# A change to a kernel

A Trainium2 kernel in Tile. Each change is traced through the code before it is run; then its result is given, and at the end why.

## The inputs

From the reference program:

~~~python
D_MODEL = 2048
BATCH = 1
SEQ = 256
DEPTH = 1
A_W = D_MODEL // 2
A_GROUPS = 8
A_GW = A_W // A_GROUPS
CHUNK = 128
B_W = D_MODEL // 2
HY_ORDER = 2
HY_EMB = 33
HY_FW = 64
HY_MIN_DECAY = -math.log(1e-2) / 1.5
HY_MAX_DECAY = -math.log(1e-2) / 0.3
C_N = 64
C_W = D_MODEL // 2
C_H = C_W // C_N
W_LORA = 48
A_LORA = 48
V_LORA = 32
G_LORA = 128
N_DIR = 2
N_BRANCH = 3
C_IN = 3 * C_W + G_LORA + N_DIR * W_LORA + N_DIR * A_LORA
N_IN = 2 * A_W + 3 * B_W + C_IN + N_BRANCH * D_MODEL
D_FF = -(-8 * D_MODEL // (3 * 256)) * 256
RMS_EPS = 1e-6
LN_EPS = 1e-5
GN_EPS = 64e-5
kernel_name = 'hybrid_gmlp_hyena_rwkv7_bidir_encoder'
_first_inputs = setup_inputs
_narrow_inputs = setup_inputs
~~~

The reference program's inputs, by name, type and shape:

~~~text
x: float32 [1, 256, 2048]
norm_mix_g: float32 [1, 2048]
w_in: float32 [1, 2048, 14656]
gm_ln_g: float32 [1, 1024]
gm_ln_b: float32 [1, 1024]
gm_ws: float32 [1, 8, 128, 128]
gm_bs: float32 [1, 8, 128]
hy_conv_w: float32 [1, 3, 3072]
hy_conv_b: float32 [1, 3072]
hy_w1: float32 [1, 33, 64]
hy_b1: float32 [1, 64]
hy_w2: float32 [1, 64, 64]
hy_b2: float32 [1, 64]
hy_w3: float32 [1, 64, 64]
hy_b3: float32 [1, 64]
hy_w4: float32 [1, 64, 4096]
hy_freq: float32 [1, 64]
hy_log_decay: float32 [1, 2, 2, 1024]
hy_bias_d: float32 [1, 2, 1024]
rw_mu_prev: float32 [1, 3392]
rw_mu_next: float32 [1, 3392]
rw_w0: float32 [1, 2, 1024]
rw_w2: float32 [1, 2, 48, 1024]
rw_a0: float32 [1, 2, 1024]
rw_a2: float32 [1, 2, 48, 1024]
rw_v0: float32 [0, 1024]
rw_v1: float32 [0, 1024, 32]
rw_v2: float32 [0, 32, 1024]
rw_g2: float32 [1, 128, 1024]
rw_k_k: float32 [1, 1024]
rw_k_a: float32 [1, 1024]
rw_r_k: float32 [1, 16, 64]
rw_ln_g: float32 [1, 1024]
rw_ln_b: float32 [1, 1024]
w_branch_a: float32 [1, 1024, 2048]
w_branch_b: float32 [1, 1024, 2048]
w_branch_c: float32 [1, 1024, 2048]
w_out: float32 [1, 2048, 2048]
norm_ffn_g: float32 [1, 2048]
w_ffn_gate: float32 [1, 2048, 5632]
w_ffn_up: float32 [1, 2048, 5632]
w_ffn_down: float32 [1, 5632, 2048]
norm_final_g: float32 [2048]
~~~

## The kernel

This version passes the check below. Parts that the changes do not touch are left out, as marked.

~~~python
import math
from collections import deque
from contextlib import ExitStack
import numpy as np
import concourse.bass as bass
import concourse.tile as tile
from concourse import mybir
F32 = mybir.dt.float32
F32R = mybir.dt.float32r
I32 = mybir.dt.int32
AF = mybir.ActivationFunctionType
ALU = mybir.AluOpType
PSUM = bass.MemoryType.PSUM
P = 128
T = 256
D = 2048
KD = D // P
W = 1024
NJ = W // P
DFF = 5632
NF = DFF // P
CH = 64
NC_ = T // CH
DECAY_C = math.exp(-0.5)
RMS_EPS = 1e-6
LN_EPS = 1e-5
GN_EPS = 64e-5
KPIECE = 4
AHEAD = 3
LEN = {"conv": 9, "filter_mlp": 6, "filter_block": 14}
ROUND = 4.0
GC = 256
RS_MAGIC = float(0x5F1FFFF9)
RS_A = 2.38924456
RS_B = 0.703952253
VEC = [
# ... lines 37 to 42 left out
VOFF = {}
# ... lines 44 to 47 left out
NVEC = _o
CST = [("ident", 128), ("bones", 128), ("ones", 128)]
CSW = [("smask", 256), ("scanm", 257), ("omask", 32)]
CSE = [("unit", 128), ("negt", T)]
COFF = {}
# ... lines 53 to 57 left out
NCS = [sum(_w for _, _w in _l) for _l in (CST, CSW, CSE)]
def shape_constants():
    c = [np.zeros((P, n), np.float32) for n in NCS]
    def put(name, a):
        a = np.asarray(a, np.float32).reshape(P, -1)
        o, n, w = COFF[name]
        c[w][:, o:o + n] = a
# ... lines 65 to 77 left out
def linspace01():
    step = np.arange(T - 1, dtype=np.float32) * (np.float32(1) / np.float32(T - 1))
    return np.concatenate([step, np.ones(1, np.float32)])
def filter_features():
    t = linspace01()
    nb = 16
    step = np.arange(nb - 1, dtype=np.float32) / np.float32(nb - 1)
    lo, hi = np.float32(1e-4), np.float32(nb - 1)
    fr = np.concatenate([lo * (np.float32(1) - step) + hi * step, hi[None]]).astype(np.float32)
    ang = (np.float32(2.0 * math.pi / T) * np.arange(T, dtype=np.float32))[:, None] * fr[None, :]
    f = np.concatenate([t[:, None], np.cos(ang), -np.sin(ang)], 1).astype(np.float32)
    return np.ascontiguousarray(f.T)
def dft_tables():
    n = np.arange(T).reshape(P, 2, 1, 1)
    k = np.arange(P)
    th = np.pi * (2 * k + 1) * n / (2 * T)
    fwd = np.concatenate([np.cos(th), -np.sin(th)], 2)
    inv = (fwd / T).transpose(3, 2, 1, 0)
    return tuple(np.ascontiguousarray(a.reshape(P, 512), dtype=np.float32) for a in (fwd, inv))
def wtiles(w):
    k, n = w.shape
    return w.reshape(k // P, P, n // P, P).transpose(2, 1, 0, 3)
def halves(x):
    return x[:, :, 0, :], x[:, :, 1, :]
def cols(v):
    return np.asarray(v).reshape(-1, P).T
def layout(inp):
# ... lines 105 to 108 left out
    A, B, C, G = wi[:, :2 * W], wi[:, 2 * W:5 * W], wi[:, 5 * W:5 * W + 3392], wi[:, 5 * W + 3392:]
# ... lines 110 to 114 left out
    o["wc"] = np.concatenate([wtiles(lora), rkv], 0)
# ... lines 116 to 123 left out
    def mu(m):
        m = m[0]
        l4 = m[3072 + 128:].reshape(4, 48)
        l4 = np.concatenate([l4, np.zeros((4, 16), np.float32)], 1).reshape(-1)
        lo = cols(np.concatenate([m[3072:3200], l4]))
        return np.concatenate([lo, cols(m[:3072]).reshape(P, 3, NJ).transpose(0, 2, 1).reshape(P, 24)], 1)
    def b3(v):
        return cols(v).reshape(P, 3, NJ).transpose(0, 2, 1).reshape(P, 24)
# ... lines 132 to 141 left out
    def pad2(a):
        return np.concatenate([x for d in range(2) for x in (a[0, d], np.zeros((16, W), np.float32))], 0)
# ... lines 144 to 158 left out
class Build:
    def __init__(self, tc, t, out, stop=None, dbg=None):
        self.tc, self.nc, self.t, self.out = tc, tc.nc, t, out
        self.stop, self.dbg = stop, dbg or {}
        self.queue = []
        self.plan, self.ready = deque(), deque()
        self.pieces = self.pool_share = 0
        self.passed = set()
    def show(self, name, ap):
        if name in self.dbg:
            self.nc.sync.dma_start(self.dbg[name], ap)
    def vec(self, name, i, n=1):
        o = VOFF[name] + i
        return self.vecs[:, o:o + n]
    def cst(self, name, a=None, b=None):
        o, n, w = COFF[name]
        b = n if b is None else b
        return self.consts[w][:, o + (a or 0):o + b]
    def wsplit(self, ap):
        nc = self.nc
        nk, n = ap.shape[1], ap.shape[2]
        w = self.wp.tile([P, 128 * KPIECE], F32, tag="w", name="w", bufs=5)
        wh = self.wp.tile([P, 128 * KPIECE], F32R, tag="wh", name="wh", bufs=5)
        wl = self.wp.tile([P, 128 * KPIECE], F32R, tag="wl", name="wl", bufs=5)
# ... lines 183 to 191 left out
    def dense(self, ap, xh, xl, ps):
        mm = self.nc.tensor.matmul
        nk = ap.shape[1]
        for k0 in range(0, nk, KPIECE):
            k1 = min(nk, k0 + KPIECE)
            wh, wl = self.take(ap[:, k0:k1, :])
            for k in range(k0, k1):
                i = k - k0
                mm(ps, wh[:, i, :], xh[:, k, :], start=(k == 0), stop=False)
                mm(ps, wh[:, i, :], xl[:, k, :], start=False, stop=False)
                self.last = mm(ps, wl[:, i, :], xh[:, k, :], start=False, stop=(k == nk - 1))
                yield
    def dense_wide(self, ap, x, ps, whole=False):
        mm = self.nc.tensor.matmul
        nk = ap.shape[1]
        for k0 in range(0, nk, KPIECE):
            k1 = min(nk, k0 + KPIECE)
            wh, wl = self.take(ap[:, k0:k1, :])
            for k in range(k0, k1):
                i = k - k0
                xk = x(k)
                if whole:
                    mm(ps[:, :T], wh[:, i, :], xk[:, 0, :], start=(k == 0), stop=False)
                    mm(ps[:, :T], wh[:, i, :], xk[:, 1, :], start=False, stop=False)
                else:
                    mm(ps, wh[:, i, :], xk.rearrange("p a t -> p (a t)"), start=(k == 0), stop=False)
                mm(ps[:, :T], wl[:, i, :], xk[:, 0, :], start=False, stop=(k == nk - 1))
    def dense_sum(self, p, ap, x, ps):
        nk = ap.shape[1]
        mm = self.nc.tensor.matmul
        for k0 in range(0, nk, KPIECE):
            wh, wl = self.take(ap[:, k0:k0 + KPIECE, :])
            for k in range(k0, k0 + KPIECE):
                i = k - k0
                mm(ps, wh[:, i, :], x[:, k].rearrange("p a t -> p (a t)"), start=(k == 0), stop=False)
                mm(ps[:, :T], wl[:, i, :], x[:, k, 0, :], start=False, stop=(k == nk - 1))
                if k < nk - 1:
                    yield
        b = p.tile([P, T], F32, tag="wide", name="wide", bufs=2)
        self.nc.scalar.copy(b, ps[:, T:])
        self.nc.vector.tensor_tensor(ps[:, :T], ps[:, :T], b, ALU.add)
        yield
    def dense_all(self, *a):
        for _ in self.dense(*a):
            pass
    def take(self, ap):
        if not self.plan and not self.ready:
            return self.wsplit(ap)
        while self.plan and len(self.ready) <= 2:
            self.ready.append(self.wsplit(self.plan.popleft()))
        return self.ready.popleft()
    def feed(self, label, gen, aps):
        self.queue.append((label, gen))
        for ap in aps:
            self.plan.extend(ap[:, k:k + KPIECE, :] for k in range(0, ap.shape[1], KPIECE))
    def fill(self, n):
        while n > 0 and self.queue:
            try:
                next(self.queue[0][1])
                n -= 1
            except StopIteration:
                self.queue.pop(0)
    def need(self, label):
        n = 0
        while any(l == label for l, _ in self.queue):
            self.fill(1)
            n += 1
        return n
    def drain(self):
        while self.queue:
            self.fill(1)
    def pst(self, tag):
        return self.pp.tile([P, 512], F32, tag=tag, name=f"ps_{tag}")
    def split(self, h, l, src, scale=None):
        nc = self.nc
        nc.scalar.copy(h, src)
        nc.vector.tensor_tensor(l, src, h.bitcast(F32), ALU.subtract)
    def rsqrt_steps(self, x, w, v):
        E = self.nc.vector
        E.tensor_scalar(w.bitcast(I32), x.bitcast(I32), -0.5, RS_MAGIC, ALU.mult, ALU.add)
        E.tensor_tensor(v, w, w, ALU.mult)
        E.tensor_tensor(v, v, x, ALU.mult)
        E.scalar_tensor_tensor(w, v, -RS_A, w, ALU.add, ALU.mult)
        yield 1
        E.scalar_tensor_tensor(v, w, -0.5 * RS_B * RS_B, w, ALU.mult, ALU.mult)
        E.tensor_tensor(v, v, x, ALU.mult)
        E.scalar_tensor_tensor(w, v, 1.5, w, ALU.add, ALU.mult)
    def rsqrt(self, *a):
        for _ in self.rsqrt_steps(*a):
            pass
    def run(self):
        tc, nc = self.tc, self.nc
        pool = lambda n, **k: tc.tile_pool(name=n, bufs=1, reuse_waits="tile", **k)
        with ExitStack() as es:
            self.pp = es.enter_context(tc.tile_pool(name="pp", bufs=2, space=PSUM))
            self.cp = es.enter_context(tc.tile_pool(name="cp", bufs=1))
            self.wp = es.enter_context(tc.tile_pool(name="wp", bufs=2))
            self.vecs = self.cp.tile([P, NVEC], F32, name="vecs")
            self.consts = {0: self.cp.tile([P, NCS[0]], F32, name="consts")}
            self.dp = es.enter_context(tc.tile_pool(name="dp", bufs=1, space=bass.MemoryType.DRAM))
            right = ExitStack()
            with ExitStack() as left:
                self.hp = left.enter_context(pool("hp"))
                self.hw = self.hp.tile([P, KD, 2, T], F32R, name="hw")
                self.hh, self.hl = self.hw[:, :, 0, :], self.hw[:, :, 1, :]
                y = {}
                def ytiles(b, es, **k):
                    yp = es.enter_context(pool("y" + b, **k))
                    y[b] = yp.tile([P, NJ, 2, T], F32R, name=f"y{b}")
                with ExitStack() as ra:
                    ytiles("a", ra, side="right")
                    self.zp = ra.enter_context(pool("zp", side="right"))
                    self.z3 = self.zp.tile([P, T], F32R, name="z3")
                    self.consts[2] = self.zp.tile([P, NCS[2]], F32, name="econsts")
# ... lines 306 to 310 left out
                    self.macc = m.tile([P, KD, T], F32, name="macc")
# ... lines 312 to 326 left out
                mw = mp.tile([P, KD, 2, T], F32R, name="mw")
# ... lines 328 to 333 left out
    def shift_mix(self, out, ps, c0, cp, cn, bias=None):
        nc = self.nc
        nc.scalar.activation(out, ps, AF.Identity, bias=0.0 if bias is None else bias, scale=c0)
        nc.vector.scalar_tensor_tensor(out[:, 1:T], ps[:, 0:T - 1], cp, out[:, 1:T], ALU.mult, ALU.add)
        nc.vector.scalar_tensor_tensor(out[:, 0:T - 1], ps[:, 1:T], cn, out[:, 0:T - 1], ALU.mult, ALU.add)
    def rwkv(self, rp, ych, ycl, y):
        nc, tc = self.nc, self.tc
        t = self.t
        self.consts[1] = rp.tile([P, NCS[1]], F32, name="wconsts")
        nc.gpsimd.dma_start(self.consts[1], t["csw"])
        c0 = rp.tile([P, 27], F32, name="c0")
        nc.vector.tensor_tensor(c0, self.vec("mup", 0, 27), self.vec("mun", 0, 27), ALU.add)
        nc.vector.tensor_scalar(c0, c0, -1.0, 1.0, ALU.mult, ALU.add)
        hb = rp.tile([P, 32], F32, name="hb")
        nc.vector.tensor_scalar(hb, self.vec("w0", 0, 32), 0.5, None, ALU.mult)
        ka1, ka0, kks = [rp.tile([P, 8], F32, name=n) for n in ("ka1", "ka0", "kks")]
        nc.vector.tensor_scalar(ka1, self.vec("k_a", 0, 8), 0.5, None, ALU.mult)
        nc.vector.tensor_scalar(ka0, ka1, -1.0, 1.0, ALU.mult, ALU.add)
        nc.vector.tensor_scalar(kks, self.vec("k_k", 0, 8), 0.125 * RS_B, None, ALU.mult)
        R = dict(c0=c0, hb=hb, ka1=ka1, ka0=ka0, kks=kks, rp=rp)
        lo = rp.tile([P, 3, T], F32, name="lo")
        for i in range(3):
            ps = self.pst("dn")
            self.dense_all(t["wc"][i], self.hh, self.hl, ps[:, :T])
            self.shift_mix(lo[:, i, :], ps[:, :T], c0[:, i:i + 1], self.vec("mup", i), self.vec("mun", i))
        nc.scalar.activation(lo[:, 1, :], lo[:, 1, :], AF.Tanh)
        nc.scalar.activation(lo[:, 0, :], lo[:, 0, :], AF.Tanh, scale=0.5)
        nc.vector.tensor_scalar(lo[:, 0, :], lo[:, 0, :], 0.5, 0.5, ALU.mult, ALU.add)
        R["lo"] = lo
        R["sb"] = [rp.tile([P, 2, P], F32, name=f"sb{i}") for i in range(3)]
        R["ar"] = [rp.tile([P, 2, NC_, 3, CH], F32, name=f"ar{i}") for i in range(2)]
        R["xf"] = rp.tile([P, 2, NC_, P], F32, name="xf")
        for x in R["sb"] + R["ar"] + [R["xf"]]:
            nc.gpsimd.memset(x, 0.0)
        R["d2"] = [self.dp.tile([32, 2, 8, 2, 32], F32, name=f"d2{i}") for i in range(2)]
        none = rp.tile([P, 256], F32, name="none", tag="kd")
        nc.gpsimd.memset(none, 0.0)
        for x in R["d2"]:
            nc.gpsimd.dma_start(x.rearrange("a b c r e -> (a b c r e)").rearrange("(p f) -> p f", p=P), none)
        fronts = {}
        def front(j):
            rk = rp.tile([P, 2, T], F32, tag="rk2", name="rk2", bufs=2)
            v = rp.tile([P, T], F32, tag="v", name="v", bufs=3)
            fronts[j] = rk, v
            for i in (1, 2, 0):
                ps = self.pst("dn")
                c = 3 + 3 * j + i
                yield from self.dense(t["wc"][c], self.hh, self.hl, ps[:, :T])
                self.shift_mix(v if i == 2 else rk[:, i, :], ps[:, :T], c0[:, c:c + 1], self.vec("mup", c), self.vec("mun", c))
        front_weights = lambda j: [t["wc"][3 + 3 * j + i] for i in (1, 2, 0)]
        res, sts = {}, {}
        merges = iter(range(KD))
        def more():
            for n in merges:
                self.feed("m", self.merge_part(rp, n, 1, y, self.macc[:, n, :], False), (t["wgt"][n, 1], t["wbr"][n, 1]))
                return
        def preps():
            for j in range(NJ):
                self.need(f"c{j}")
                yield from self.wkv_prep(R, j, fronts[j], res)
                if j + 2 < NJ:
                    yield from self.after("v", j - 1)
                    self.feed(f"c{j + 2}", front(j + 2), front_weights(j + 2))
        def scores():
            for j in range(NJ):
                yield from self.after("prep", j)
                yield from self.after("chain", j - 2)
                yield from self.wkv_scores(R, j, res[j], sts)
        def inverses():
            for j in range(NJ):
                yield from self.after("blocks", j)
                yield from self.wkv_inverse(R, j, sts[j])
        def chains():
            for j in range(NJ):
                yield from self.after("inverse", j)
                yield from self.wkv_chain(R, j, res[j], sts.pop(j))
        def norms():
            for j in range(NJ):
                yield from self.after("chain", j)
                yield from self.wkv_norm(R, j, res.pop(j), ych, ycl)
# ... lines 414 to 424 left out
    def threads(self, live, more):
        active, credit, still = 1, 0.0, 0
        while live:
            steps = 0
            for g in list(live):
                with self.tc.issue_after(self.last.ins):
                    step = next(g, self)
                if step is self:
                    live.remove(g)
                elif step:
                    steps += 1
                    credit += ROUND / active
                    while credit >= 1:
# ... lines 438 to 440 left out
                        credit -= 1
            still = 0 if steps else still + 1
            assert still < 8
            active = max(1, steps)
    def weave(self, gens, steps, lead=0):
        live = [g if isinstance(g, tuple) else (0, g) for g in gens]
        total = sum(LEN[g.__name__] for _, g in live)
        self.fill(lead)
# ... lines 449 to 466 left out
    def wkv_prep(self, R, j, front, res):
        nc = self.nc
        rp = R["rp"]
        V, S, G = nc.vector, nc.scalar, nc.gpsimd
        tl = lambda sh, name, bufs=1: rp.tile([P] + sh, F32, tag=name, name=name, bufs=bufs)
        mult, add = ALU.mult, ALU.add
        rk2, v = front
        r, k = rk2[:, 0, :], rk2[:, 1, :]
        wa = rp.tile([P, 2, P], F32, tag="kd", name="wa")
# ... lines 476 to 479 left out
        cum = tl([2, T], "cum")
        sm = self.cst("scanm")
        pd = [self.pst("big") for _ in range(2)]
        for i in range(2):
            for d in range(2):
                rows = slice(64 * d, 64 * d + 64)
                nc.tensor.matmul(pd[d][:, i * T:(i + 1) * T], wa[rows, i, :],
                                 R["lo"][rows, 1 + i, :], start=True, stop=True, tile_position=(64 * d, 0))
        for d in range(2):
            ps = pd[d]
            tw = tl([T], "tw")
            for i, z in enumerate((tw, ta[:, d, :])):
                c = 16 * i + 8 * d + j
                S.activation(z, ps[:, i * T:(i + 1) * T], AF.Tanh, bias=R["hb"][:, c:c + 1], scale=0.5)
            V.tensor_scalar(tw, tw, 0.5, 0.5, mult, add)
            if d == 0:
                V.tensor_tensor_scan(cum[:, 0, :], sm[:, :T], tw, 0.0, mult, add)
            else:
                V.tensor_tensor_scan(cum[:, 1, ::-1], sm[:, T:0:-1], tw[:, ::-1], 0.0, mult, add)
            yield 1
        sq = tl([T], "sq")
        S.activation(sq, k, AF.Square, scale=self.vec("k_k", j))
        ps = self.pst("big")
        nc.tensor.matmul(ps[:, :T], self.cst("bones"), sq, start=True, stop=True)
        yield 1
        kk, rv = tl([T], "kk"), tl([T], "rk")
        V.tensor_scalar(sq, ps[:, :T], 1e-24 / 64.0, None, ALU.max)
        yield from self.rsqrt_steps(sq, kk, rv)
        V.scalar_tensor_tensor(kk, k, R["kks"][:, j:j + 1], kk, mult, mult)
        yield 1
        yield from self.after("chain", j - 2)
        E = tl([2, NC_, CH + 1], "E")
        G.memset(E[:, 0, :, 0:1], 1.0)
        G.memset(E[:, 1, :, CH:CH + 1], 1.0)
        cv = cum.rearrange("p d (c e) -> p d c e", e=CH)
        S.activation(E[:, 0, :, 1:], cv[:, 0], AF.Exp, scale=-DECAY_C)
        S.activation(E[:, 1, :, :CH], cv[:, 1], AF.Exp, scale=-DECAY_C)
        S.activation(cum, cum, AF.Exp, scale=DECAY_C)
        wc = tl([2, NC_], "wc", 2)
        G.tensor_scalar(wc[:, 0, :], E[:, 0, :, CH], 64.0, None, mult)
        G.tensor_copy(wc[:, 1, :], E[:, 1, :, 0])
        Einc = (E[:, 0, :, 1:], E[:, 1, :, :CH])
        Eexc = (E[:, 0, :, :CH], E[:, 1, :, 1:])
        yield from self.after("bk", j - 1)
        bk = tl([2, 2, 256], "bk")
        bkx = bk.rearrange("p d c (x e) -> p d c x e", e=CH)
        ar = R["ar"][j % 2]
        ara = ar.rearrange("p d (g c) x e -> p d g (c x e)", c=2)[:, :, :, CH:CH + 4 * CH].rearrange(
            "p d g (c f) -> p d g c f", c=2)[:, :, :, :, :CH]
        g4 = lambda z: z.rearrange("p (g c e) -> p g c e", c=2, e=CH)
        h4 = lambda z: z.rearrange("p (g c) e -> p g c e", c=2)
        q4 = lambda z: z.rearrange("p (c e) -> p c e", e=CH)
        q22 = lambda z: z.rearrange("p (c x e) -> p c x e", x=2, e=CH)
        kd = tl([2, T], "kd")
        for d in range(2):
            Ei = cum[:, d, :]
            V.tensor_scalar(kd[:, d, :], ta[:, d, :], R["ka1"][:, j:j + 1], R["ka0"][:, j:j + 1], mult, add)
            G.tensor_tensor(kd[:, d, :], kd[:, d, :], k, mult)
            V.scalar_tensor_tensor(ta[:, d, :], ta[:, d, :], 1.0, Ei, add, mult)
            V.scalar_tensor_tensor(bkx[:, d, :, 1:3, :], q22(ta[:, d, :]), -0.5, q22(kk), mult, mult)
            G.tensor_tensor(bkx[:, d, :, 0::3, :], q22(kd[:, d, :]), q22(Ei), mult)
            G.tensor_tensor(ara[:, d], g4(kk), h4(Eexc[d]), mult)
            V.tensor_tensor(ar[:, d, :, 2, :], q4(r), Einc[d], mult)
            yield 1
        res[j] = [v, wc, bk, ar]
        self.passed.add(("prep", j))
        yield from self.after("out", j - 2)
        rk = tl([T], "rk")
        G.tensor_tensor(rk, kd[:, 0, :], kd[:, 1, :], add)
        V.scalar_tensor_tensor(rk, r, self.vec("r_k", j), rk, mult, mult)
        ps = self.pst("big")
        nc.tensor.matmul(ps[:, :T], self.cst("bones"), rk, start=True, stop=True)
        bon = tl([T], "bon", 2)
        V.scalar_tensor_tensor(bon, ps[:, :T], 64.0, v, mult, mult)
        res[j] += bon, g2
        yield 1
    def after(self, what, j):
        while j >= 0 and (what, j) not in self.passed:
            yield 0
    def wkv_scores(self, R, j, pre, sts):
        nc = self.nc
        rp = R["rp"]
        V, S, G = nc.vector, nc.scalar, nc.gpsimd
        tl = lambda sh, name, bufs=1: rp.tile([P] + sh, F32, tag=name, name=name, bufs=bufs)
        mult, add = ALU.mult, ALU.add
        ident = self.cst("ident")
        v, wcs, bk, ar = pre[:4]
        sc = tl([2, 2, NC_, P], "sc", 2)
        for d in range(2):
            m = self.cst("smask", 128 * d, 128 * d + 128).unsqueeze(1).broadcast_to([P, NC_, P])
            ph = [self.pst("big") for _ in range(2)]
            def score(c, h):
                rows = slice(64 * h, 64 * h + 64)
                return nc.tensor.matmul(ph[h][:, c * P:(c + 1) * P], bk[rows, d, c // 2, (c % 2) * P:(c % 2) * P + P],
                                        ar[rows, d, c, 1 - c % 2::1 + c % 2, :], start=True, stop=True, tile_position=(64 * h, 0))
            first = score(0, 1)
            with self.tc.issue_after(first.ins):
                for c, h in [(c, h) for c in range(NC_) for h in (1, 0)][1:]:
                    score(c, h)
            for h in range(2):
                V.tensor_tensor(sc[:, d, h, :, :], ph[h].rearrange("p (c n) -> p c n", n=P), m, mult)
            yield 1
        Md = tl([2, P], "Md")
        for hb in range(2):
            for b in range(2):
                qq = 64 * hb + 32 * b
                rows = slice(qq, qq + 32)
                src = sc.rearrange("p d h c n -> p (d h) c n")[rows, :, 1 - hb::2, 32 * b:32 * b + 32]
                dst = Md[rows].rearrange("p d (h c e) -> p (d h) c e", c=2, e=32)
                S.copy(dst, src)
        Mu = tl([P], "Mu")
        V.transpose(Mu, Md[:, 1, :])
        d1 = self.dp.tile([2, 4, P, 32], F32, tag="d1", name="d1", bufs=2)
        Mo = tl([2, P], "Mo", 2)
        for d, z in enumerate((Md[:, 0, :], Mu)):
            z = z.rearrange("p (u e) -> p u e", e=32)
            nc.sync.dma_start(d1[d].rearrange("u p e -> p u e"), z)
            G.tensor_tensor(Mo[:, d, :].rearrange("p (u e) -> p u e", e=32), z,
                            self.cst("omask").unsqueeze(1).broadcast_to([P, 4, 32]), mult)
        sts[j] = [sc, d1, Mo]
        self.passed.add(("blocks", j))
        yield 1
        bkT = tl([2, NC_, P], "bkT", 2)
        for d in range(2):
            ps = self.pst("big")
            for c in range(NC_):
                nc.tensor.transpose(ps[:, c * P:(c + 1) * P], bk[:, d, c // 2, (c % 2) * P:(c % 2) * P + P], ident)
            S.copy(bkT[:, d, :, :], ps.rearrange("p (c n) -> p c n", n=P))
            yield 1
        self.passed.add(("bk", j))
        sts[j] += bkT,
    def wkv_inverse(self, R, j, st):
        nc = self.nc
        rp = R["rp"]
        V, S, D = nc.vector, nc.scalar, nc.sync
        tl = lambda sh, name, bufs=1: rp.tile([P] + sh, F32, tag=name, name=name, bufs=bufs)
        mult, add = ALU.mult, ALU.add
        d1, Mo = st[1:3]
        Z = tl([2, 2, P], "Z")
        N = Z[:, 1].rearrange("p a (b c) -> p (a b) c", c=16)
# ... lines 620 to 624 left out
        Y, Yt = tl([8, 16], "Y"), Z[:, 0, 0, :40]
        D.dma_start(Y, self.t["rows"])
        yield 1
        yield 1
        for k in range(15):
            n, w = 15 - k, k // 2 + 1
            z = Yt[:, :w * n].rearrange("p (c t) -> p c t", t=n)
            first = V.tensor_tensor(z, N[:, k, k + 1:].unsqueeze(1).broadcast_to([P, w, n]), Y[:, :w, k:k + 1].broadcast_to([P, w, n]), mult)
            if k == 0:
                self.tc.keep_in_program_order(first)
            V.tensor_tensor(Y[:, :w, k + 1:], Y[:, :w, k + 1:], z, add)
            if k % 4 == 3:
# ... lines 637 to 643 left out
        XX = tl([4, P], "XX")
# ... lines 645 to 648 left out
        blocks = [(d, u, q) for d in range(2) for u in range(4) for q in range(4)]
        ps = self.pst("inv")
        for d, u, q in blocks:
            r, o = slice(32 * q, 32 * q + 32), slice(32 * u, 32 * u + 32)
            nc.tensor.matmul(ps[r, P * d + 32 * u:P * d + 32 * u + 32], Mo[r, d, o], Z[r, 1, d, o], start=True, stop=True,
                             tile_position=(32 * q, 32 * q))
        T0 = tl([2, P], "T0")
        S.copy(T0, ps[:, :2 * P].rearrange("p (d n) -> p d n", d=2))
        yield 1
        ps = self.pst("inv")
        for d, u, q in blocks:
            r, o = slice(32 * q, 32 * q + 32), slice(32 * u, 32 * u + 32)
            nc.tensor.matmul(ps[r, P * d + 32 * u:P * d + 32 * u + 32], T0[r, d, o], Z[r, 0, d, o], start=True, stop=True,
                             tile_position=(32 * q, 32 * q))
        V.tensor_tensor(XX[:, :2], Z[:, 0], ps[:, :2 * P].rearrange("p (d n) -> p d n", d=2), add)
        V.transpose(XX[:, 2:].rearrange("p a b -> p (a b)"), XX[:, :2].rearrange("p a b -> p (a b)"))
        st += XX,
        yield 1
        self.passed.add(("inverse", j))
    def wkv_chain(self, R, j, pre, st):
        nc = self.nc
        rp = R["rp"]
        V, S, G = nc.vector, nc.scalar, nc.gpsimd
        tl = lambda sh, name, bufs=1: rp.tile([P] + sh, F32, tag=name, name=name, bufs=bufs)
        mult, add = ALU.mult, ALU.add
        ident = self.cst("ident")
        v, wcs, bk, ar = pre[:4]
        sc, _, _, bkT, XX = st
        units = [(d, c, h) for h in range(2) for cp in range(2) for d in range(2) for c in (2 * cp, 2 * cp + 1)]
        at = lambda z, c, h: XX[:, z, 32 * (2 * h + c // 2):32 * (2 * h + c // 2) + 32]
        X, XT = lambda d, c, h: at(2 - d, c, h), lambda d, c, h: at(3 * d, c, h)
        XF = R["xf"]
        def place(q, d, b):
            hb = q // 2
            steps = slice(1 - hb, None, 2) if d == 0 else slice(2 + hb, None if hb == 0 else 0, -2)
            return XF[32 * q:32 * q + 32, :, steps, 64 * hb + 32 * b:64 * hb + 32 * b + 32]
        u4 = lambda z: z.rearrange("p (h c e) -> p h c e", h=2, e=32)
        for d in range(2):
            for q in range(4):
                S.copy(place(q, d, q % 2), u4(XX[32 * q:32 * q + 32, 3 * d, :]))
        ps = self.pst("inv")
        for (d, c, h) in units:
            hb = 1 - c % 2
            src, dst = (0, 1) if d == 0 else (1, 0)
            qs, qd = 64 * hb + 32 * src, 64 * hb + 32 * dst
            w = 32 * (2 * h + c // 2)
            nc.tensor.matmul(ps[qd:qd + 32, w:w + 32], sc[qs:qs + 32, d, h, c, 32 * dst:32 * dst + 32],
                             X(d, c, h)[qs:qs + 32], start=True, stop=True, tile_position=(qs, qd))
        T1 = tl([P], "T1")
        S.copy(T1, ps[:, :P])
        yield 1
        ps = self.pst("inv")
        for (d, c, h) in units:
            hb = 1 - c % 2
            src, dst = (0, 1) if d == 0 else (1, 0)
            qs, qd = 64 * hb + 32 * src, 64 * hb + 32 * dst
            w = 32 * (2 * h + c // 2)
            nc.tensor.matmul(ps[qs:qs + 32, w:w + 32], T1[qd:qd + 32, w:w + 32],
                             XT(d, c, h)[qd:qd + 32], start=True, stop=True, tile_position=(qd, qs))
        for hb in range(2):
            for d in range(2):
                q = 2 * hb + d
                (S.copy if d else V.tensor_copy)(place(q, d, 1 - d), u4(ps[32 * q:32 * q + 32, :P]))
        yield 1
        self.passed.add(("whole", j))
        UV = tl([2, 2, 2, P], "UV")
        ps = self.pst("big")
        for i in range(2):
            nc.tensor.transpose(ps[:, i * P:(i + 1) * P], v[:, i * P:(i + 1) * P], ident)
        for par in range(2):
            rows = slice(64 * par, 64 * par + 64)
            src = ps[rows, :T].rearrange("p (c n) -> p c n", n=P).unsqueeze(1).broadcast_to([64, 2, 2, P])
            (S.copy if par else V.tensor_copy)(UV[rows, :, :, par, :], src)
        self.passed.add(("v", j))
        at_step = lambda i: [(d, i if d == 0 else 3 - i) for d in range(2)]
        pv = self.pst("ch")
        for i in range(NC_):
            for h in range(2):
                for d, c in at_step(i):
                    kh, hb = c % 2, 1 - c % 2
                    o = P * i + 64 * h
                    nc.tensor.matmul(pv[64 * hb:64 * hb + 64, o:o + 64], sc[64 * kh:64 * kh + 64, d, h, c, 0:CH],
                                     UV[64 * kh:64 * kh + 64, d, c // 2, c % 2, 64 * h:64 * h + 64],
                                     start=True, stop=True, tile_position=(64 * kh, 64 * hb))
        KV = tl([NC_, P], "KV")
        S.copy(KV, pv.rearrange("p (i n) -> p i n", n=P))
        yield 1
        for i in range(NC_):
            Pm = KV[:, i, :]
            if i:
                pv = self.pst("ch")
                for d, c in at_step(i):
                    nc.tensor.matmul(pv[:, :P], ar[:, d, c, 0:2, :], R["sb"][i - 1][:, d, :], start=(d == 0), stop=(d == 1))
                Pm = tl([P], "T1")
                V.tensor_tensor(Pm, pv[:, :P], KV[:, i, :], add)
                yield 1
            ct = self.pst("inv")
            for h in range(2):
                nc.tensor.matmul(ct[:, 64 * h:64 * h + 64], XF[:, h, i, :], Pm[:, 64 * h:64 * h + 64], start=True, stop=True)
            for d, c in at_step(i):
                hb = 1 - c % 2
                rows = slice(64 * hb, 64 * hb + 64)
                (S.copy if d else V.tensor_copy)(UV[rows, d, c // 2, c % 2, :], ct[rows, :P])
            yield 1
            if i < 3:
                ct = self.pst("inv")
                Sn, flat = R["sb"][i], lambda z: z.rearrange("p d n -> p (d n)")
                if i:
                    nc.tensor.matmul(ct[:, :2 * P], ident, flat(R["sb"][i - 1]), start=True, stop=False)
                for d, c in at_step(i):
                    nc.tensor.matmul(ct[:, P * d:P * d + P], bkT[:, d, c, :], UV[:, d, c // 2, c % 2, :],
                                     start=(i == 0 and d == 0), stop=(d == 1))
                for d, c in at_step(i):
                    wc = wcs[:, d, c:c + 1]
                    if d == 0:
                        V.scalar_tensor_tensor(Sn[:, d, :], ct[:, :P], wc, self.cst("bones"), mult, mult)
                    else:
                        for h in range(2):
                            rows = slice(64 * h, 64 * h + 64)
                            S.activation(Sn[rows, d, 64 * h:64 * h + 64], ct[rows, P + 64 * h:P + 64 * h + 64], AF.Copy, scale=wc[rows])
                yield 1
        ps = self.pst("big")
        for i in range(1, NC_):
            for d, c in at_step(i):
                nc.tensor.matmul(ps[:, c * CH:(c + 1) * CH], R["sb"][i - 1][:, d, :], ar[:, d, c, 2, :],
                                 start=(i == 1 and d == 0), stop=False)
        for i in range(NC_):
            for d, c in at_step(i):
                for h in range(2):
                    nc.tensor.matmul(ps[64 * h:64 * h + 64, c * CH:(c + 1) * CH], UV[:, d, c // 2, c % 2, 64 * h:64 * h + 64],
                                     sc[:, d, h, c, CH:], start=False, stop=(i == 3 and d == 1), tile_position=(0, 64 * h))
        y2 = tl([T], "y2")
        S.copy(y2, ps[:, :T])
        yield 1
        pre.append(y2)
        self.passed.add(("chain", j))
    def wkv_norm(self, R, j, pre, ych, ycl):
        nc = self.nc
        rp = R["rp"]
        V, S, G = nc.vector, nc.scalar, nc.gpsimd
        tl = lambda sh, name, bufs=1: rp.tile([P] + sh, F32, tag=name, name=name, bufs=bufs)
        mult, add = ALU.mult, ALU.add
        bon, g2, yy = pre[4:]
        ps = self.pst("big")
        nc.tensor.matmul(ps[:, :T], self.cst("bones"), yy, start=True, stop=True)
        V.tensor_tensor(yy, yy, ps[:, :T], ALU.subtract)
        sq2 = tl([T], "sq2")
        yield 1
        S.activation(sq2, yy, AF.Square)
        ps = self.pst("big")
        nc.tensor.matmul(ps[:, :T], self.cst("bones"), sq2, start=True, stop=True)
        pg = self.pst("big")
        nc.tensor.matmul(pg[:, :T], g2, R["lo"][:, 0, :], start=True, stop=True)
        yield 1
        V.tensor_scalar(sq2, ps[:, :T], GN_EPS, None, add)
# ... lines 804 to 806 left out
        V.scalar_tensor_tensor(yy, yy, -RS_B, rn, mult, mult)
        S.activation(yy, yy, AF.Identity, bias=self.vec("ln_b", j), scale=self.vec("ln_g", j))
        G.tensor_tensor(yy, yy, bon, add)
        V.tensor_tensor(yy, yy, pg[:, :T], mult)
# ... lines 811 to 814 left out
    def filter_mlp(self, p, zs):
        nc, t = self.nc, self.t
        V, S = nc.vector, nc.scalar
        mult, add = ALU.mult, ALU.add
        feat = p.tile([33, T], F32, name="feat")
        hw1 = p.tile([33, P], F32, name="hw1")
        hw23 = p.tile([64, 2, P], F32, name="hw23")
        hvec = p.tile([P, 4], F32, name="hvec")
# ... lines 823 to 832 left out
        for l in range(3):
            w = hw1 if l == 0 else hw23[:, l - 1, :]
            ps = self.pst("inv")
            nc.tensor.matmul(ps[:, :T], w, z[:w.shape[0]], start=True, stop=True)
            a = p.tile([P, T], F32, name=f"fa{l}", tag="fa", bufs=1)
            n = p.tile([P, T], F32, name=f"fn{l}", tag="fn", bufs=1)
# ... lines 839 to 845 left out
            z = p.tile([P, T], F32, name=f"fz{l}")
            S.activation(z, a, AF.Sin)
            yield 1
        self.show("z3", z)
        S.copy(zs, z)
        V.tensor_tensor(zs[64:, :], z[64:, :], zs[64:, :].bitcast(F32), ALU.subtract)
    def filter_weights(self, p, o, g):
        nc = self.nc
        c0 = o * W + g * GC
        w = p.tile([P, 2, GC], F32, tag="w4", name="w4", bufs=1)
# ... lines 856 to 859 left out
        wh = p.tile([P, 2, GC], F32R, tag="w4h", name="w4h", bufs=1)
        wl = p.tile([P, 2, GC], F32R, tag="w4l", name="w4l", bufs=1)
        nc.scalar.copy(wh, w)
        nc.vector.tensor_tensor(wl, w, wh.bitcast(F32), ALU.subtract)
        self.w4 = wh, wl
        yield
    def filter_block(self, p, z3, edec, o, g, nxt, out):
        nc, t = self.nc, self.t
        V, S, G = nc.vector, nc.scalar, nc.gpsimd
        mult, add = ALU.mult, ALU.add
# ... lines 870 to 873 left out
        fh = p.tile([P, 2, 2, GC], F32R, tag="fh", name="fh", bufs=1)
        fl = p.tile([P, 2, 2, GC], F32R, tag="fl", name="fl", bufs=1)
        for i in range(GC // P):
            h = p.tile([P, 2, T], F32, tag="h", name="h", bufs=1)
            dec = p.tile([P, 2, T], F32, tag="dec", name="dec", bufs=1)
            ps = self.pst("big")
            for d in range(2):
                e = 8 * (2 * d + o) + 2 * g + i
                S.activation(dec[:, d, :], self.cst("negt"), AF.Exp, scale=edec[:, e:e + 1])
                q = ps[:, d * T:(d + 1) * T]
                nc.tensor.matmul(q, wh[:, d, i * P:(i + 1) * P], z3, start=True, stop=False)
                nc.tensor.matmul(q, wl[:, d, i * P:(i + 1) * P], z3, start=False, stop=True)
            yield 1
            V.tensor_tensor(h, ps.rearrange("p (d t) -> p d t", d=2), dec, mult)
            s1 = p.tile([P, 2], F32, tag="s1", name="s1", bufs=2)
# ... lines 889 to 900 left out
            for q in range(2):
                for e in range(2):
                    c = (2 * q + e) * P
                    nc.tensor.transpose(ps[:, c:c + P], dec[:, q, e::2], self.cst("ident"))
            lc = slice(i * P, (i + 1) * P)
            pv = ps.rearrange("p (q e c) -> p q e c", q=2, e=2)
            self.split(fh[:, :, :, lc], fl[:, :, :, lc], pv)
            yield 1
        if nxt is not None:
            next(nxt)
        yield 1
        H = p.tile([P, 2, 2, GC], F32, tag="H", name="H", bufs=2)
        ps = []
# ... lines 914 to 921 left out
    def plus_minus(self, p, out, ps):
        fl = lambda z: z.rearrange("p a b -> p (a b)")
        odd = p.tile([P, 512], F32, tag="odd", name="odd", bufs=2)
        self.nc.scalar.copy(odd, ps[1])
        self.nc.vector.tensor_tensor(fl(out[:, 0]), ps[0], odd, ALU.add)
        self.nc.vector.tensor_tensor(fl(out[:, 1]), ps[0], odd, ALU.subtract)
    def dft(self, ps, ri, e, xh, xl):
        fh, fl = [z[:, e, ri, :] for z in self.dftf]
        mm = self.nc.tensor.matmul
        mm(ps, fh, xh, start=True, stop=False)
        mm(ps, fh, xl, start=False, stop=False)
        mm(ps, fl, xh, start=False, stop=True)
    def tables(self, p):
        nc = self.nc
        tabs = []
        for nm in ("dftf", "dfti"):
            raw = p.tile([P, 512], F32, name="raw" + nm)
# ... lines 939 to 941 left out
        for i, nm in enumerate(("dftf", "dfti")):
            h = p.tile([P, 2, 2, P], F32R, name=nm + "h")
            l = p.tile([P, 2, 2, P], F32R, name=nm + "l")
# ... lines 945 to 951 left out
    def hyena(self, bp, ybh, ybl, ys):
        nc, t = self.nc, self.t
        V, S, G = nc.vector, nc.scalar, nc.gpsimd
        mult, add = ALU.mult, ALU.add
        ih, il = self.dfti
        edec = self.edec
        tl = lambda sh, name, dt=F32, bufs=1: bp.tile([P] + sh, dt, tag=name, name=name, bufs=bufs)
        NG = GC // P
        fronts = {}
        def front(g):
            xs = fronts[g] = [bp.tile([P, NG, T], F32, tag=f"x{i}", name=f"x{i}", bufs=2) for i in range(3)]
            for i in (2, 0, 1):
                for jj in range(NG):
                    c = 3 * (NG * g + jj) + i
                    ps = self.pst("dn")
                    yield from self.dense_sum(bp, t["wb"][c], self.hw, ps)
                    self.shift_mix(xs[i][:, jj, :], ps[:, :T], self.vec("cw1", c), self.vec("cw0", c),
                                   self.vec("cw2", c), bias=self.vec("cb", c))
        Hs, zs, z3 = {}, {}, self.z3
        def conv(o, g):
            H = Hs.pop((o, g))
            x1, x2, v = fronts[g]
            flat = lambda z: z.rearrange("p a b -> p (a b)")
            def to_time(src):
                ps = self.pst("ch")
                for e in range(2):
                    for i in range(NG):
                        c = e * GC + i * P
                        nc.tensor.transpose(ps[:, c:c + P], src[:, i, e::2], self.cst("ident"))
                return ps
# ... lines 982 to 994 left out
            X = tl([2, 2, GC], "X")
# ... lines 996 to 1033 left out
                    nc.tensor.transpose(ps[:, c:c + P], zt[:, e, i * P:(i + 1) * P], self.cst("ident"))
# ... lines 1035 to 1064 left out
    def gmlp(self, p, yah, yal):
        nc, t = self.nc, self.t
        V, S, G = nc.vector, nc.scalar, nc.gpsimd
        mult, add = ALU.mult, ALU.add
        mm = nc.tensor.matmul
        tl = lambda sh, name, dt=F32, bufs=1: p.tile([P] + sh, dt, name=name, bufs=bufs)
# ... lines 1071 to 1091 left out
        ps = [[self.pst("dn" if nb == 0 else "big") for _ in range(2)] for nb in range(2)]
# ... lines 1093 to 1097 left out
        for k in range(KD):
# ... lines 1099 to 1127 left out
            if k % 2 and mlp is not None:
                if next(mlp, 0) == 0:
                    mlp = None
                    self.edec = self.zp.tile([P, 32], F32, name="edec")
# ... lines 1132 to 1193 left out
    def merge_part(self, p, n, b, y, out, first, wide=False):
        nc, t = self.nc, self.t
        ps = self.pst("dn")
        dense = lambda w, x: self.dense_sum(p, w, x, ps) if wide else self.dense(w, *halves(x), ps[:, :T])
        yield from dense(t["wgt"][n, b], self.hw)
        th = p.tile([P, T], F32, tag="th", name="th", bufs=1)
        nc.scalar.activation(th, ps[:, :T], AF.Tanh, scale=0.5)
        ps = self.pst("dn")
# ... lines 1202 to 1207 left out
    def merge_last(self, mp, y, mw):
        nc = self.nc
        for n in range(KD):
# ... lines 1211 to 1213 left out
            th = mp.tile([P, T], F32, tag="th", name="th", bufs=2)
# ... lines 1215 to 1219 left out
            s = mp.tile([P, T], F32, tag="s", name="s", bufs=2)
# ... lines 1221 to 1226 left out
    def outproj(self, p, mw):
        nc, t = self.nc, self.t
        V, S, G = nc.vector, nc.scalar, nc.gpsimd
        x1 = self.x1 = p.tile([P, KD, T], F32, name="x1")
        gw = self.gw = p.tile([P, KD, 2, T], F32R, name="gw")
# ... lines 1232 to 1234 left out
        acc = p.tile([P, T], F32, name="acc")
# ... lines 1236 to 1246 left out
    def sumsq(self, p, acc, x, n):
        if n == 0:
            self.nc.scalar.activation(acc, x, AF.Square)
            self.nc.vector.tensor_scalar(acc, acc, RMS_EPS * D / P, None, ALU.add)
            return
        s = p.tile([P, T], F32, tag="sq", name="sq", bufs=2)
        self.nc.scalar.activation(s, x, AF.Square)
        if n < KD - 1:
            self.nc.gpsimd.tensor_tensor(acc, acc, s, ALU.add)
        return s
    def token_rstd(self, p, acc, nm, last):
        nc = self.nc
        ps = self.pst("big")
        nc.tensor.matmul(ps[:, :T], self.cst("ones"), acc, start=True, stop=False)
        nc.tensor.matmul(ps[:, :T], self.cst("ones"), last, start=False, stop=True)
        r = p.tile([P, T], F32, name=nm)
        w = p.tile([P, T], F32, tag="rw", name="rw", bufs=1)
        self.rsqrt(ps[:, :T], r, w)
        return r
    def ffn(self, p, hp):
        nc, t = self.nc, self.t
        V, S, G = nc.vector, nc.scalar, nc.gpsimd
        hid = []
        for n in range(NF):
# ... lines 1271 to 1274 left out
            a = p.tile([P, T], F32, tag="fa", name="fa", bufs=2)
            b = p.tile([P, T], F32, tag="fb", name="fb", bufs=2)
# ... lines 1277 to 1282 left out
            h = hp.tile([P, 2, T], F32R, name=f"hid{n}")
            self.split(h[:, 0, :], h[:, 1, :], a)
            hid.append(h)
        acc = p.tile([P, T], F32, name="acc2")
        gf = p.tile([P, KD], F32, name="gf")
# ... lines 1288 to 1304 left out
OUTS = [((P, KD, T), "float32")]
def kernel(**inputs):
    import concourse.bacc as bacc
    from concourse.bass_utils import run_bass_kernel_spmd
    arrays = layout(inputs)
    nc = bacc.Bacc("TRN2", target_bir_lowering=False, num_devices=1)
    aps = {n: nc.dram_tensor(f"in_{n}_dram", a.shape, F32, kind="ExternalInput").ap() for n, a in arrays.items()}
    out = nc.dram_tensor("out_0_dram", (P, KD, T), F32, kind="ExternalOutput").ap()
    with tile.TileContext(nc) as tc:
        Build(tc, aps, out).run()
    r = run_bass_kernel_spmd(nc, [{f"in_{n}_dram": a for n, a in arrays.items()}], core_ids=[0])
    got = r.results[0]["out_0_dram"]
    return np.ascontiguousarray(got.transpose(2, 1, 0).reshape(1, T, D))
~~~

## The check

Each version is built for the chip and then run in the instruction-level simulator with its race detector on. The run must end, and the outputs must be finite and agree with the reference within bounds. A version can fail by a data race, a semaphore race, a deadlock, NaN or inf, wrong values, a read of memory that it has not written, or a refusal by the build. The simulator fills memory that was never written with NaN and refuses most reads of bytes that still belong to an earlier tile. Tile gives a tile its slot at its first write; tiles of one tag take their slots in the order in which the code first writes them, while other ready work may be reordered; a deadlock over slots is found when the kernel is built.

## Change 1, to the kernel above

~~~diff
--- before.py
+++ after.py
@@ -360,11 +360,10 @@
         nc.scalar.activation(lo[:, 0, :], lo[:, 0, :], AF.Tanh, scale=0.5)
         nc.vector.tensor_scalar(lo[:, 0, :], lo[:, 0, :], 0.5, 0.5, ALU.mult, ALU.add)
         R["lo"] = lo
-        R["sb"] = [rp.tile([P, 2, P], F32, name=f"sb{i}") for i in range(3)]
-        R["ar"] = [rp.tile([P, 2, NC_, 3, CH], F32, name=f"ar{i}") for i in range(2)]
+        R["sb"] = [rp.tile([P, 2, CH], F32, name=f"sb{i}") for i in range(3)]
+        R["ar"] = [rp.tile([P, 2, NC_, 2, CH], F32, name=f"ar{i}") for i in range(2)]
         R["xf"] = rp.tile([P, 2, NC_, P], F32, name="xf")
-        for x in R["sb"] + R["ar"] + [R["xf"]]:
-            nc.gpsimd.memset(x, 0.0)
+        nc.gpsimd.memset(R["xf"], 0.0)
         R["d2"] = [self.dp.tile([32, 2, 8, 2, 32], F32, name=f"d2{i}") for i in range(2)]
         none = rp.tile([P, 256], F32, name="none", tag="kd")
         nc.gpsimd.memset(none, 0.0)
@@ -516,7 +515,7 @@
         S.activation(E[:, 1, :, :CH], cv[:, 1], AF.Exp, scale=-DECAY_C)
         S.activation(cum, cum, AF.Exp, scale=DECAY_C)
         wc = tl([2, NC_], "wc", 2)
-        G.tensor_scalar(wc[:, 0, :], E[:, 0, :, CH], 64.0, None, mult)
+        G.tensor_copy(wc[:, 0, :], E[:, 0, :, CH])
         G.tensor_copy(wc[:, 1, :], E[:, 1, :, 0])
         Einc = (E[:, 0, :, 1:], E[:, 1, :, :CH])
         Eexc = (E[:, 0, :, :CH], E[:, 1, :, 1:])
@@ -524,10 +523,6 @@
         bk = tl([2, 2, 256], "bk")
         bkx = bk.rearrange("p d c (x e) -> p d c x e", e=CH)
         ar = R["ar"][j % 2]
-        ara = ar.rearrange("p d (g c) x e -> p d g (c x e)", c=2)[:, :, :, CH:CH + 4 * CH].rearrange(
-            "p d g (c f) -> p d g c f", c=2)[:, :, :, :, :CH]
-        g4 = lambda z: z.rearrange("p (g c e) -> p g c e", c=2, e=CH)
-        h4 = lambda z: z.rearrange("p (g c) e -> p g c e", c=2)
         q4 = lambda z: z.rearrange("p (c e) -> p c e", e=CH)
         q22 = lambda z: z.rearrange("p (c x e) -> p c x e", x=2, e=CH)
         kd = tl([2, T], "kd")
@@ -538,8 +533,8 @@
             V.scalar_tensor_tensor(ta[:, d, :], ta[:, d, :], 1.0, Ei, add, mult)
             V.scalar_tensor_tensor(bkx[:, d, :, 1:3, :], q22(ta[:, d, :]), -0.5, q22(kk), mult, mult)
             G.tensor_tensor(bkx[:, d, :, 0::3, :], q22(kd[:, d, :]), q22(Ei), mult)
-            G.tensor_tensor(ara[:, d], g4(kk), h4(Eexc[d]), mult)
-            V.tensor_tensor(ar[:, d, :, 2, :], q4(r), Einc[d], mult)
+            G.tensor_tensor(ar[:, d, :, 0, :], q4(kk), Eexc[d], mult)
+            V.tensor_tensor(ar[:, d, :, 1, :], q4(r), Einc[d], mult)
             yield 1
         res[j] = [v, wc, bk, ar]
         self.passed.add(("prep", j))
@@ -571,7 +566,7 @@
             def score(c, h):
                 rows = slice(64 * h, 64 * h + 64)
                 return nc.tensor.matmul(ph[h][:, c * P:(c + 1) * P], bk[rows, d, c // 2, (c % 2) * P:(c % 2) * P + P],
-                                        ar[rows, d, c, 1 - c % 2::1 + c % 2, :], start=True, stop=True, tile_position=(64 * h, 0))
+                                        ar[rows, d, c], start=True, stop=True, tile_position=(64 * h, 0))
             first = score(0, 1)
             with self.tc.issue_after(first.ins):
                 for c, h in [(c, h) for c in range(NC_) for h in (1, 0)][1:]:
@@ -721,61 +716,62 @@
             (S.copy if par else V.tensor_copy)(UV[rows, :, :, par, :], src)
         self.passed.add(("v", j))
         at_step = lambda i: [(d, i if d == 0 else 3 - i) for d in range(2)]
-        pv = self.pst("ch")
-        for i in range(NC_):
+        half = [slice(0, 64), slice(64, 128)]
+        def from_v(i):
+            pv = self.pst("ch")
             for h in range(2):
                 for d, c in at_step(i):
                     kh, hb = c % 2, 1 - c % 2
-                    o = P * i + 64 * h
-                    nc.tensor.matmul(pv[64 * hb:64 * hb + 64, o:o + 64], sc[64 * kh:64 * kh + 64, d, h, c, 0:CH],
-                                     UV[64 * kh:64 * kh + 64, d, c // 2, c % 2, 64 * h:64 * h + 64],
-                                     start=True, stop=True, tile_position=(64 * kh, 64 * hb))
-        KV = tl([NC_, P], "KV")
-        S.copy(KV, pv.rearrange("p (i n) -> p i n", n=P))
-        yield 1
+                    nc.tensor.matmul(pv[half[hb], 64 * h:64 * h + 64], sc[half[kh], d, h, c, 0:CH],
+                                     UV[half[kh], d, c // 2, c % 2, half[h]], start=(h == 0), stop=(i == 0 and h == 1),
+                                     tile_position=(64 * kh, 64 * hb))
+            return pv
+        pv = from_v(0)
         for i in range(NC_):
-            Pm = KV[:, i, :]
             if i:
-                pv = self.pst("ch")
-                for d, c in at_step(i):
-                    nc.tensor.matmul(pv[:, :P], ar[:, d, c, 0:2, :], R["sb"][i - 1][:, d, :], start=(d == 0), stop=(d == 1))
-                Pm = tl([P], "T1")
-                V.tensor_tensor(Pm, pv[:, :P], KV[:, i, :], add)
-                yield 1
+                for h in range(2):
+                    for d, c in at_step(i):
+                        hb = 1 - c % 2
+                        nc.tensor.matmul(pv[half[hb], 64 * h:64 * h + 64], ar[half[h], d, c, 0, :], R["sb"][i - 1][half[h], d, :],
+                                         start=False, stop=(h == 1), tile_position=(64 * h, 64 * hb))
+            Pm = tl([P], "T1")
+            S.copy(Pm, pv[:, :P])
+            yield 1
             ct = self.pst("inv")
             for h in range(2):
-                nc.tensor.matmul(ct[:, 64 * h:64 * h + 64], XF[:, h, i, :], Pm[:, 64 * h:64 * h + 64], start=True, stop=True)
+                for d, c in at_step(i):
+                    hb = 1 - c % 2
+                    nc.tensor.matmul(ct[half[hb], half[h]], XF[half[hb], h, i, half[hb]], Pm[half[hb], half[h]],
+                                     start=True, stop=True, tile_position=(64 * hb, 64 * hb))
             for d, c in at_step(i):
                 hb = 1 - c % 2
-                rows = slice(64 * hb, 64 * hb + 64)
-                (S.copy if d else V.tensor_copy)(UV[rows, d, c // 2, c % 2, :], ct[rows, :P])
+                S.copy(UV[half[hb], d, c // 2, c % 2, :], ct[half[hb], :P])
             yield 1
             if i < 3:
                 ct = self.pst("inv")
-                Sn, flat = R["sb"][i], lambda z: z.rearrange("p d n -> p (d n)")
+                Sn = R["sb"][i]
                 if i:
-                    nc.tensor.matmul(ct[:, :2 * P], ident, flat(R["sb"][i - 1]), start=True, stop=False)
+                    for h in range(2):
+                        nc.tensor.matmul(ct[half[h], :P], ident[half[h], half[h]], R["sb"][i - 1][half[h]].rearrange("p d n -> p (d n)"),
+                                         start=True, stop=False, tile_position=(64 * h, 64 * h))
                 for d, c in at_step(i):
-                    nc.tensor.matmul(ct[:, P * d:P * d + P], bkT[:, d, c, :], UV[:, d, c // 2, c % 2, :],
-                                     start=(i == 0 and d == 0), stop=(d == 1))
+                    for h in range(2):
+                        nc.tensor.matmul(ct[half[h], 64 * d:64 * d + 64], bkT[:, d, c, half[h]], UV[:, d, c // 2, c % 2, half[h]],
+                                         start=(i == 0 and d == 0), stop=(d == 1), tile_position=(0, 64 * h))
                 for d, c in at_step(i):
-                    wc = wcs[:, d, c:c + 1]
-                    if d == 0:
-                        V.scalar_tensor_tensor(Sn[:, d, :], ct[:, :P], wc, self.cst("bones"), mult, mult)
-                    else:
-                        for h in range(2):
-                            rows = slice(64 * h, 64 * h + 64)
-                            S.activation(Sn[rows, d, 64 * h:64 * h + 64], ct[rows, P + 64 * h:P + 64 * h + 64], AF.Copy, scale=wc[rows])
+                    S.activation(Sn[:, d, :], ct[:, 64 * d:64 * d + 64], AF.Copy, scale=wcs[:, d, c:c + 1])
+                pv = from_v(i + 1)
                 yield 1
         ps = self.pst("big")
         for i in range(1, NC_):
             for d, c in at_step(i):
-                nc.tensor.matmul(ps[:, c * CH:(c + 1) * CH], R["sb"][i - 1][:, d, :], ar[:, d, c, 2, :],
-                                 start=(i == 1 and d == 0), stop=False)
+                for h in range(2):
+                    nc.tensor.matmul(ps[half[h], c * CH:(c + 1) * CH], R["sb"][i - 1][half[h], d, :], ar[half[h], d, c, 1, :],
+                                     start=(i == 1 and d == 0), stop=False, tile_position=(64 * h, 64 * h))
         for i in range(NC_):
             for d, c in at_step(i):
                 for h in range(2):
-                    nc.tensor.matmul(ps[64 * h:64 * h + 64, c * CH:(c + 1) * CH], UV[:, d, c // 2, c % 2, 64 * h:64 * h + 64],
+                    nc.tensor.matmul(ps[half[h], c * CH:(c + 1) * CH], UV[:, d, c // 2, c % 2, half[h]],
                                      sc[:, d, h, c, CH:], start=False, stop=(i == 3 and d == 1), tile_position=(0, 64 * h))
         y2 = tl([T], "y2")
         S.copy(y2, ps[:, :T])
~~~

### Trace

1. The diff, hunk by hunk.
- `rwkv`: `sb` shrinks to [P,2,64] and `ar` to [P,2,4,2,64]. The memsets of `sb` and `ar` go, and the memset of `xf` stays.
- `wc[:, 0, :]` becomes a plain copy of `E[:, 0, :, CH]`, without the factor 64.
- `wkv_prep`: the `ara`, `g4` and `h4` views go. `ar` slot 0 takes kk·Eexc and slot 1 takes r·Einc.
- `score`: the moving operand becomes `ar[rows, d, c]`.
- `wkv_chain`: `KV` goes. `from_v(i)` writes one "ch" tile per step, and the state matmuls accumulate onto it. The XF, state and output matmuls become 64×64 or 128×64 tiles, and the copies move to ScalarE.

2. Is anything read unwritten now that the memsets are gone? The prep loop writes `ar[:, d, :, 0, :]` and `ar[:, d, :, 1, :]` for d=0,1, which is the whole tile, before `("prep", j)` passes. `S.activation(Sn[:, d, :], ...)` writes all of `sb[i]` at step i<3. The first reads of `sb[i-1]` come at step i≥1 and in the final loop, so every byte has a writer.

3. Does `score` get the same operand? For even c the old slice was `1::1`, slots 1 and 2. For odd c it was `0::2`, slots 0 and 2. In both cases that is [kk·Eexc, r·Einc], 128 columns, and the new `ar[rows, d, c]` holds the same pair in the same order. Each h still has its own bank `ph[h]`.

4. Is the factor 64 needed? The old d=0 path multiplied by `bones` and the d=1 path did not. The use of `bones` for means in `wkv_norm`, and the `64.0` in `bon`, fit entries of 1/64 that the factor cancelled. `shape_constants` is partly left out. With `bones` gone from this path, dropping 64 is consistent with that reading.

5. `from_v(0)`, with `at_step(0)` = [(0,0),(1,3)].
- h=0, d=0: kh=0, hb=1, row tile 0, output partitions 64–127, columns 0–63, start.
- h=0, d=1: kh=1, hb=0, row tile 64, output partitions 0–63, columns 0–63, start.
- h=1: the same partitions, columns 64–127, no start.

The Trainium skill, "PSUM — Partial Sum Buffer", states that a first matmul clears the written-bits of the whole bank on the quadrants it writes. So the h=1 matmuls find clear bits and overwrite. Row tile 0 goes only to quadrants 2–3 and row tile 64 only to quadrants 0–1, so these four matmuls never meet in a bank × quadrant. At i=1, [(0,1),(1,2)] swaps the halves, and the pairing stays disjoint.

6. The state matmuls into `pv`, i=1, [(0,1),(1,2)], with `tile_position=(64 * h, 64 * hb)`, in issue order:
- A: h=0, d=0, hb=0: row tile 0, partitions 0–63, columns 0–63.
- B: h=0, d=1, hb=1: row tile 0, partitions 64–127, columns 0–63.
- C: h=1, d=0, hb=0: row tile 64, partitions 0–63, columns 64–127.
- D: h=1, d=1, hb=1: row tile 64, partitions 64–127, columns 64–127.

All bits over [128,128] were set by `from_v(1)`, so each matmul accumulates, and the arithmetic equals the old `pv + KV`.

Do two row tiles write one bank × quadrant? A and C write quadrants 0–1 of the same bank from row tiles 0 and 64. B and D do the same on quadrants 2–3. All four are 64×64 tiles of one tiling mode, issued back to back on TensorE.

7. What orders A against C? Their columns are disjoint, so no data dependency links them, and no other engine touches `pv` between them. The Trainium skill, "TensorE: Matmul & The Clock Gate", says matmuls start and end in program order, but it also says matmuls in distinct row groups run concurrently, a few ns apart. Program order therefore leaves A and C in flight together.

The PSUM page states that different row tiles cannot access one bank at the same time, that software must synchronise them, and that two such writes into one bank × quadrant raise the collision error. Tile gives two TensorE instructions queue order only. No printed line puts a wait between A and C, nor gives each h its own PSUM tile, as `pd[d]` and `ph[h]` do. This is an unordered same-bank pair.

8. A second pair lies across the boundary with `from_v(1)`. It wrote quadrants 0–1 from row tile 64 (d=0, kh=1, hb=0), and A then accumulates onto the same bytes from row tile 0. A reads `sb[0]`, so it waits on the ScalarE activation. That activation waits on the `ct` matmuls issued before `from_v(1)`, not on `from_v(1)` itself. Unless Tile adds a wait for the overlapping bytes, this pair is also unordered. At i=2 and i=3 both patterns repeat with the halves swapped, for every j.

9. The XF matmuls use position (64hb, 64hb), so row tile and output quadrants go together and no quadrant sees two row tiles. Every matmul has start and stop, and a later start clears bits but not data. `place` writes only the block at partitions of half hb and columns 64hb onward, so the diagonal blocks carry all the content. `ct[:, :P]` is fully written before the copies read it.

10. The state update. At i=0, d=0 starts for both h on disjoint quadrants, and d=1 writes columns 64–127 onto clear bits. At i≥1 the identity matmuls write `ct[half[h], :P]` from 64×64 tiles, and the full-row `bkT` matmuls accumulate onto them. For h=1 this is row position 64 followed by row position 0 in another tiling mode, on quadrants 2–3. The Trainium skill does not say how writes of two tiling modes overlap, so this stays a possible conflict. The values match the old diagonal blocks.

11. The final `ps`. At i=1, d=0 starts on both halves, columns 64–127, which clears the bank. Each chunk's first write then overwrites and later writes add. Chunk 0, for example, gets (1,0) at i=3 first. The change from 64×64 tiles to full-row tiles carries the same open question as step 10.

12. Slots. "ch" has 2 buffers. `pv` of step i is released by `S.copy(Pm, ...)` before `from_v(i + 1)` is written, so one tile is held across yields. `Pm` shares tag "T1" with `T1`, whose readers are the second `units` loop, issued earlier. SBUF use falls. The new operands are ScalarE reading PSUM with an SBUF scale, and GpSimd working on SBUF only, and both are legal.

13. Weighing. Shapes, written-bits, values and slots all close. The row-tile pair of steps 6–7 sits in the printed lines and arises on every schedule, first at j=0, i=1. Steps 8, 10 and 11 are weaker and possible only. A build-time check could name the pair first, but the printed lines point to a PSUM bank conflict in the run. The forecast is a data race.

Verdict before the run: it fails with a data race (chance of passing: 17 in 100).

### Result

The version failed with a data race.

~~~text
PsumBankConflict: PSUM bank conflict (core 0): PE WRITE(ps_ch_7114) and the earlier PE WRITE(ps_ch_7114) both use PSUM bank 6, partitions 0-31, and nothing orders them: the earlier instruction is PE instruction #3324 and engine PE is only synchronized with PE instructions through #3321. PSUM collision: two Tensor Engine matmuls from different row tiles (stationary operands at SBUF partitions 64 and 0, tiling mode 64x64) write the same PSUM bank quadrant (partitions 0-63 and 0-63) without ordering. The PE array runs different row tiles of one tiling mode concurrently; on trn2 this is NRT error 1004 (PSUM_COLLISION) at 4 or more fp32 columns per matmul and silently wrong sums at 1-2 columns.
Prior Instruction I-7117 :  PE Matmult out=[dt.float32@ps_ch_7114_set+64:[[512, 64], [1, 64]]] in=[dt.float32@UV_6997_set+65728:[[1024, 64], [1, 64]], dt.float32@sc_6253_set+131712:[[2048, 64], [1, 64]]] start_tensor_calc=False stop_tensor_calc=False tile_size=(64, 64) tile_position=(64, 0) 
Current Instruction I-7149 :  PE Matmult wait:S[Activation_49]>=685 out=[dt.float32@ps_ch_7114_set:[[512, 64], [1, 64]]] in=[dt.float32@sb0_5765_set:[[128, 64], [1, 64]], dt.float32@ar0_5768_set+128:[[1024, 64], [1, 64]]] start_tensor_calc=False stop_tensor_calc=False tile_size=(64, 64) tile_position=(0, 0) 
~~~

## Trying a fix

Step 8 found this pair: I-7117 is `from_v(1)` (h=1, d=0, c=1) at tile_position (64, 0), I-7149 is A at (0, 0), both on bank 6, partitions 0-63. Steps 6-7's pair remains behind it. A repair needs a second bank for the state writes with h equal to hb.

~~~diff
--- before.py
+++ after.py
@@ -730,11 +730,15 @@
         for i in range(NC_):
             if i:
+                py = self.pst("ch")
                 for h in range(2):
                     for d, c in at_step(i):
                         hb = 1 - c % 2
-                        nc.tensor.matmul(pv[half[hb], 64 * h:64 * h + 64], ar[half[h], d, c, 0, :], R["sb"][i - 1][half[h], d, :],
-                                         start=False, stop=(h == 1), tile_position=(64 * h, 64 * hb))
+                        nc.tensor.matmul((py if h == hb else pv)[half[hb], half[h]], ar[half[h], d, c, 0, :], R["sb"][i - 1][half[h], d, :],
+                                         start=(h == hb), stop=True, tile_position=(64 * h, 64 * hb))
             Pm = tl([P], "T1")
             S.copy(Pm, pv[:, :P])
+            if i:
+                for hb in range(2):
+                    V.tensor_tensor(Pm[half[hb], half[hb]], Pm[half[hb], half[hb]], py[half[hb], half[hb]], add)
             yield 1
             ct = self.pst("inv")
~~~

In `pv`, half hb now receives only row tile 64(1-hb), and in `py` only row tile 64hb. The diagonal blocks join in `Pm` by fp32 adds. Both "ch" slots are used, but `pv` and `py` are read out before `from_v(i + 1)` needs one. The main risk is the mixed tiling modes of steps 10 and 11, where row tile 64 precedes full-row tiles in one bank; the message speaks of one mode, so a pass is more likely. Chance of passing: 77 in 100.

The patched version passed the check.

The pass confirms that the reported pair is gone, with the accumulation and the slots sound; nothing was run on a chip. The patch cures the fault. It gives up summing each step in one tile: steps from i=1 take both "ch" slots and two VectorE adds. "needs a second bank" is too strong, since an effective wait would also do.

## Why change 1 failed

The message and the Trainium skill, "PSUM — Partial Sum Buffer", give the same rule: two row tiles of one tiling mode writing one bank × quadrant collide unless synchronised. At 64 columns a chip raises error 1004 when they overlap in time. In the original kernel the V products, with `hb = 1 - kh`, had a tile to themselves, so each quadrant saw one row tile; the state matmuls wrote another tile. Change 1 sums both in one tile, where the state matmuls with `h == hb` bring a second row tile to the quadrants. At I-7149, PE is synchronised only through #3321, and I-7117 is #3324.

The trace in hindsight. The rule was right, but the trace ranked the wrong pair first. Step 8 holds the reported boundary. Its "the same bytes" fits the h=0 matmul of `from_v(1)`, while the message names the h=1 matmul, on columns 64–127.

Step 13 is false in calling step 8 "weaker and possible only": A is issued before C, so it fails first. Step 8's "halves swapped" fails at i=3, where d=0 has hb=0, as at i=1. Step 5's "these four matmuls never meet" holds only between the two row tiles: the h=0 and h=1 matmuls of one d share bank and quadrants, which is harmless because they use one row tile.

The A–C pair was never reported by a run; the patched version lacks it. The mixed-mode matmuls of steps 10 and 11 stand in the patched version, which passes; that settles nothing about the chip. Step 4 guessed at left-out `shape_constants`; the pass supports it.

To carry over. When a change makes row-tiled matmuls share one PSUM bank, list the row tile and output quadrants of every matmul into it in issue order, including those from an earlier call. Any quadrant of that bank written from two row tiles of one tiling mode needs a wait or an explicit drain that covers the earlier matmul, or a separate bank, even on disjoint columns.
